# A change to a kernel

A Trainium2 kernel in raw Bass. Each change is traced through the code before it is run; then its result is given, and at the end why.

## The inputs

From the reference program:

~~~python
D_MODEL = 1024
BATCH = 1
SEQ = 256
DEPTH = 1
N_META = 16
S5_GROUP = 16
S5_GROUPS = 32
S5_WIDTH = S5_GROUP * S5_GROUPS
S5_STATE = 64
DT_MIN = 0.001
DT_MAX = 0.1
HG_HEADS = 4
HG_HEAD_DIM = 128
HG_WIDTH = HG_HEADS * HG_HEAD_DIM
CHUNK = 64
N_BRANCH = 2
IN_WIDTH = S5_WIDTH + 4 * HG_WIDTH + N_BRANCH * D_MODEL
IN_SPLITS = (S5_WIDTH, S5_WIDTH + HG_WIDTH, S5_WIDTH + 2 * HG_WIDTH,
             S5_WIDTH + 3 * HG_WIDTH, S5_WIDTH + 4 * HG_WIDTH)
N_EXPERTS = 32
TOP_K = 4
D_EXPERT = D_MODEL
SWIGLU_ALPHA = 1.702
SWIGLU_LIMIT = 7.0
MOE_BLOCK = 256
EPS = 1e-6
kernel_name = "hybrid_s5_hgrn2_moe_meta"
~~~

The reference program's inputs, by name, type and shape:

~~~text
x: float32 [1, 256, 1024]
meta_tokens: float32 [16, 1024]
norm1_gain: float32 [1, 1024]
w_in: float32 [1, 1024, 4608]
s5_lambda_re: float32 [1, 32, 64]
s5_lambda_im: float32 [1, 32, 64]
s5_log_dt: float32 [1, 32]
s5_b_re: float32 [1, 32, 64, 16]
s5_b_im: float32 [1, 32, 64, 16]
s5_c_re: float32 [1, 32, 16, 64]
s5_c_im: float32 [1, 32, 16, 64]
s5_d: float32 [1, 32, 16]
s5_w_glu: float32 [1, 512, 512]
hgrn_lb_logits: float32 [2, 512]
hgrn_norm_gain: float32 [1, 512]
w_branch_s5: float32 [1, 512, 1024]
w_branch_hgrn: float32 [1, 512, 1024]
w_out: float32 [1, 1024, 1024]
norm2_gain: float32 [1, 1024]
w_router: float32 [1, 1024, 32]
b_router: float32 [1, 32]
w_gate_up: float32 [1, 32, 1024, 2048]
b_gate_up: float32 [1, 32, 2048]
w_down: float32 [1, 32, 1024, 1024]
b_down: float32 [1, 32, 1024]
final_norm_gain: float32 [1024]
~~~

## The kernel

This version passes the check below. Parts that the changes do not touch are left out, as marked.

~~~python
from contextlib import ExitStack
import numpy as np
import concourse.bass as bass
from concourse import mybir
F32 = mybir.dt.float32
I32 = mybir.dt.int32
U32 = mybir.dt.uint32
ALU = mybir.AluOpType
ACT = mybir.ActivationFunctionType
AX = mybir.AxisListType.X
P = 128
META, SEQ = 16, 256
TOK = META + SEQ
D = 1024
KD = D // P
W5 = 512
KW = W5 // P
HEADS = 4
STATES = 32 * 64
ST = STATES // P
TT = SEQ // P
E = 32
TOPK = 4
SLOTS = 64
EXTRA = 16
ITEMS = E + EXTRA
PIECES = 12
PC = 2048
EPS = 1e-6
# ... lines 30 to 34 left out
C_ID, C_TRI, C_MASK = 0, P, 2 * P
C_T = C_MASK + len(LEVELS) * 64
C_IE = C_T + TOK
# ... lines 38 to 60 left out
def build(nc, a, out):
    with ExitStack() as ctx:
# ... lines 63 to 69 left out
        xnT = sb("xnT", [P, KD, TOK])
        uT = sb("uT", [P, KW, TOK])
        v_a = sb("v_a", [P, TT, W5])
        v_m = sb("v_m", [META, W5])
        ogT = sb("ogT", [P, KW, SEQ])
        gates = sb("gates", [P, 2 * KD, SEQ])
        w_mix = sb("w_mix", [P, 10240])
        ones = sb("ones", [P, P])
        prow = sb("prow", [32, P])
        pcol = sb("pcol", [P, 32])
# ... lines 80 to 85 stand in the diff
        idx = sb("idx", [1, ITEMS + 2], I32)
        def at(t, lo, *dims):
# ... lines 88 to 95 left out
        ident = cst[:, C_ID:C_ID + P]
        tri = cst[:, C_TRI:C_TRI + P]
        steps = cst[:, C_T:C_T + TOK]
        iota_e = cst[:, C_IE:C_IE + E]
# ... lines 100 to 104 left out
        xmn = ringf[0:META, 4 * PC:4 * PC + D]
        xm = ringf[0:META, 4 * PC + 1024:4 * PC + 1024 + D]
        s5r = at(ringf[0:ST], 4 * PC + 2112, 8, P)
# ... lines 108 to 128 left out
        xs = at(ringf, H0 + 4096, D)
        xs2 = at(ringf, H0 + 5120, D)
        junk = at(ringf, H0 + 6144, 976)
        M0 = B0
        y5 = at(ringf, M0, KW, SEQ)
# ... lines 134 to 143 left out
        qe = at(ringf, M0 + 3072, 1024)
# ... lines 145 to 150 left out
        o2 = at(ringf, M0 + 7232, 1024)
        yh = at(ringf, M0 + 8256, KW, SEQ)
        orn = at(ringf, M0 + 6208, 1024)
        w_out = at(ringf, 0, KD, D)
        mrg = xnT
        w_glu = at(w_mix, 0, KW, W5)
        w_b5 = at(w_mix, 2048, KW, D)
        w_bh = at(w_mix, 6144, KW, D)
        x2 = at(w_mix, 0, TT, D)
        x2T = at(w_mix, 2048, KD, SEQ)
# ... lines 161 to 165 left out
        ysl = at(w_mix, 6656, 512)
        ctr = at(w_mix, 7168, SEQ)
        pick = at(w_mix, 7424, TT, SLOTS)
        pickw = at(w_mix, 7552, TT, 2, SLOTS)
        ohb = at(w_mix, 7808, SLOTS)
        wrt = at(w_mix, 9472, KD, E)
# ... lines 172 to 178 stand in the diff
        mx = [rout[:, 320 + 8 * t:328 + 8 * t] for t in range(TT)]
        nmx = [rout[:, 336 + t:337 + t] for t in range(TT)]
        den = [rout[:, 338 + t:339 + t] for t in range(TT)]
        ixf = [rout[:, 340 + 4 * t:344 + 4 * t] for t in range(TT)]
        cnt, cx, first = (rout[0:E, 348 + j:349 + j] for j in range(3))
        neg = rout[0:E, 352:352 + P]
        oh = rout[0:E, 480:480 + ITEMS]
        ohc = rout[0:E, 528:528 + ITEMS]
        j3 = rout[0:E, 576:624]
        slT = rout[0:E, 640:640 + SEQ]
        wtT = rout[0:E, 896:896 + SEQ]
# ... lines 190 to 196 stand in the diff
                    bz_ready b_turned b_laid c_turned c_laid
                    proj proj_free bu bu_free ph rounded sines scanned xs5 y_add ysum ydone
                    gelu_in gelu_sig g5_ready glu_mm glu_sig f_sig q_sig og_sig f_ready logf
                    kq_ready decay_in decay_out level_in level_mm level_used diag_mm
                    eb_in eb_out kh_in kh_exp kh_ready kh_turned khT_ready st_mm st0_ready st1_ready stot_ready
# ... lines 202 to 208 stand in the diff
            s[n] = sem(n)
        landed = [sem(f"landed{i}") for i in range(PIECES)]
        x_d = a["x"].rearrange("b (t p) d -> p (b t) d", p=P)
# ... lines 212 to 214 left out
        GROUPS = [0, 2, 1, 3, 4, 5, 6, 7, 8]
        NG = len(GROUPS)
        def expert_piece(q, e, i):
            if i < KD:
                src = gu_d[:, bass.ds(e * KD + i, 1), :]
                dst = ring[:, i:i + 1, :]
            else:
                src = dn_d[:, bass.ds(e * KD + 2 * (i - KD), 2), :]
                dst = ring[:, i, :].rearrange("p (a n) -> p a n", a=2)
            q.dma_start(dst, src).then_inc(landed[i], 16)
# ... lines 225 to 231 stand in the diff
                    used += 3 if GROUPS[n - 2] == 3 else 4
                    sp.wait_ge(s["proj"], used)
                g = GROUPS[n]
                sp.dma_start(win[n % 2], win_d[:, :, g * 512:(g + 1) * 512]).then_inc(s["win%d" % (n % 2)], 16)
                if n == 2:
                    sp.dma_start(w_glu, a["s5_w_glu"].rearrange("l (k p) n -> p (l k) n", p=P)).then_inc(s["glu_w"], 16)
                if n == 4:
                    sp.dma_start(w_b5, a["w_branch_s5"].rearrange("l (k p) n -> p (l k) n", p=P)).then_inc(s["branch5_w"], 16)
                if n == 5:
                    sp.dma_start(w_bh, a["w_branch_hgrn"].rearrange("l (k p) n -> p (l k) n", p=P)).then_inc(s["branchh_w"], 16)
# ... lines 242 to 255 stand in the diff
            sp.wait_ge(s["idx_ready"], 1)
            n_items = sp.value_load(idx[0:1, ITEMS:ITEMS + 1], min_val=E, max_val=ITEMS - 1)
            with sp.Fori(1, n_items) as w:
                e = sp.value_load(idx[0:1, bass.ds(w, 1)], min_val=0, max_val=E - 1)
# ... lines 260 to 267 stand in the diff
        def _(pool):
            nc.gpsimd.memset(ones[:, :], 1.0).then_inc(s["ones_set"], 1)
# ... lines 270 to 276 stand in the diff
            n_ach = [0]
            def link(ins):
                n_ach[0] += 1
                ins.then_inc(s["ach"], 1)
                act.wait_ge(s["ach"], n_ach[0])
# ... lines 282 to 294 stand in the diff
            act.dma_start(bre, a["s5_b_re"].rearrange("l (i g) p h -> (g p) (l i) h", g=2)).then_inc(s["bload"], 16)
# ... lines 296 to 301 stand in the diff
            f(s5r[:, 4, :], s5r[:, 2, :], ACT.Exp).then_inc(s["s5r_exp"], 1)
# ... lines 303 to 313 stand in the diff
                f(turns, steps, ACT.Identity, scale=s5c[:, 1, i:i + 1]).then_inc(s["ph"], 1)
            def sines_of(i):
# ... lines 316 to 318 left out
                f(sinT[i % 2], frac[i % 2], ACT.Sin, scale=-TWO_PI)
# ... lines 320 to 322 left out
                f(cosT[i % 2], absf, ACT.Sin, scale=-TWO_PI, bias=zero_c[:, 1:2]).then_inc(s["sines"], 1)
            n_proj = [0]
            def proj_copy(dst, rows=P):
                n = n_proj[0]
# ... lines 327 to 339 stand in the diff
            def next_proj():
                d = dsts.pop(0)
                proj_copy(*d) if isinstance(d, tuple) else proj_copy(d)
            for i in range(ST):
                if i + 1 < ST:
                    sines_of(i + 1)
                if i + 2 < ST:
# ... lines 347 to 349 left out
            f(yt, yt, ACT.Sigmoid, scale=GELU_C).then_inc(s["gelu_sig"], 1)
            act.wait_ge(s["acol"], 1)
            f(small[:, 20:24], small[:, 16:20], ACT.Sigmoid, scale=-1.0).then_inc(s["acol"], 1)
# ... lines 353 to 362 left out
            f(yt, ogT[:, :, :], ACT.Sigmoid).then_inc(s["og_sig"], 1)
# ... lines 364 to 373 left out
                f(dec, dec, ACT.Exp).then_inc(s["decay_out"], 1)
                next_proj()
# ... lines 376 to 384 stand in the diff
            for t in range(TT):
                f(ex[t], lg[t], ACT.Exp, bias=nmx[t]).then_inc(s["exped"], 1)
            act.wait_ge(s["idx_ready"], 1)
            n_items = act.value_load(idx[0:1, ITEMS:ITEMS + 1], min_val=E, max_val=ITEMS - 1)
            def combine_parts(w):
                act.wait_ge(s["ct_mm"], w + 1)
                f(ctr, ps[5][:, 0:SEQ], ACT.Copy).then_inc(s["ct_ready"], 1)
            with act.Fori(0, n_items) as w:
                combine_parts(w)
                act.wait_ge(s["gate_in"], w + 1)
                f(sgm, gt, ACT.Sigmoid, scale=1.702).then_inc(s["gate_sg"], 1)
                act.wait_ge(s["piece_used"], (w + 1) * PIECES)
                f(ysl, ps[4][:, :], ACT.Copy).then_inc(s["ysl_ready"], 1)
# ... lines 398 to 401 left out
        def _(pe):
            def mm(o, l, r, start, stop):
                return nc.tensor.matmul(o, l, r, start=start, stop=stop, skip_group_check=True)
            def tr(o, i, n=P):
                return nc.tensor.transpose(o, i, ident[0:n, 0:n])
            pe.wait_ge(s["consts"], 16)
            pe.wait_ge(s["ones_set"], 1)
            pe.wait_ge(s["rows"], 80)
            tr(ps[6][:, 0:32], prow[:, :], 32).then_inc(s["rows_turned"], 1)
            for t in range(TT):
                pe.wait_ge(s["xs_ready"], t + 1)
                for k in range(KD):
                    last = tr(ps[2 * t + k // 4][:, (k % 4) * P:(k % 4 + 1) * P], (xs, xs2)[t][:, k * P:(k + 1) * P])
                last.then_inc(s["turned_x"], 1)
            pe.wait_ge(s["xs_ready"], 3)
# ... lines 417 to 426 stand in the diff
                if m == 0:
                    pe.wait_ge(s["win%d" % (n % 2)], 16 * (n // 2 + 1))
                q = n_proj[0]
                n_proj[0] += 1
                if q >= 2:
                    pe.wait_ge(s["proj_free"], q - 1)
                for k in range(KD):
                    if g == 3:
                        lo, hi = ((META, META + P), (META + P, TOK), (0, META))[m]
                        last = mm(ps[q % 2][0:hi - lo, :], xnT[:, k, lo:hi], win[n % 2][:, k, :], k == 0, k == KD - 1)
                    else:
                        lo = 0 if g in (0, 2) else META
                        last = mm(ps[q % 2][:, 0:TOK - lo], win[n % 2][:, k, m * P:(m + 1) * P], xnT[:, k, lo:TOK],
                                  k == 0, k == KD - 1)
                last.then_inc(s["proj"], 1)
            def bu(i):
# ... lines 443 to 445 left out
                for c in range(2):
                    last = mm(ps[2 + 2 * (i % 2) + c][:, 0:TOK], blk[r:r + 32, c, i // 4, :], uT[r:r + 32, i // 4, :], True, True)
                last.then_inc(s["bu"], 1)
            def y_of(i):
                pe.wait_ge(s["xs5"], i + 1)
                r, t = 32 * (i % 4), i // 4
                o = ps[6 + t // 2][r:r + 32, (t % 2) * SEQ:(t % 2 + 1) * SEQ]
# ... lines 453 to 460 stand in the diff
                    last = tr(ps[2 + c][:, t * P:(t + 1) * P], bz[:, c, t, :])
            last.then_inc(s["b_turned"], 1)
            for c in range(2):
                for t in range(4):
                    last = tr(ps[4 + c][:, t * P:(t + 1) * P], cz[:, c, t, :])
            last.then_inc(s["c_turned"], 1)
            tiles = [(n, m) for n in range(1, NG) for m in range(3 if GROUPS[n] == 3 else 4)]
            pe.wait_ge(s["b_laid"], 1)
            pe.wait_ge(s["proj_free"], 4)
# ... lines 470 to 479 left out
            pe.wait_ge(s["glu_w"], 16)
# ... lines 481 to 499 left out
            for n, m in enumerate(LEVELS):
                pe.wait_ge(s["level_in"], n + 1)
                if n >= 2:
                    pe.wait_ge(s["level_used"], n - 1)
# ... lines 504 to 521 left out
            for h in range(HEADS):
                for c in range(TT):
                    j = 2 * h + c
                    o = ps[4 + j // 4][:, (j % 4) * P:(j % 4 + 1) * P]
# ... lines 526 to 580 stand in the diff
            last.then_inc(s["tr_mm"], 1)
            pe.wait_ge(s["cnt_ready"], 1)
            mm(ps[2][0:E, 1:2], tri[0:E, 0:E], cx, True, True)
            mm(ps[2][0:1, 2:3], ones[0:E, 0:1], cx, True, True).then_inc(s["start_mm"], 1)
            pe.wait_ge(s["oh_ready"], 1)
            for t in range(TT):
                o = ps[4 + t]
                mm(o[:, 0:ITEMS], slT[:, t * P:(t + 1) * P], oh, True, False)
                mm(o[:, 0:ITEMS], neg, ohc, False, True)
# ... lines 590 to 601 stand in the diff
                    pe.wait_ge(s["xg_ready"], w)
                for k in range(KD):
                    for t in range(TT):
                        last = mm(ps[2][:, k * SLOTS:(k + 1) * SLOTS], x2[:, t, k * P:(k + 1) * P], pick[:, t, :],
                                  k == 0 and t == 0, t == TT - 1)
                last.then_inc(s["gathered"], 1)
            def turn_last(w1):
                pe.wait_ge(s["w_pickw"], w1)
                pe.wait_ge(s["added1"], w1)
# ... lines 611 to 613 left out
            def add_last(w):
                pe.wait_ge(s["ct_ready"], w + 1)
                pe.wait_ge(s["ysl_ready"], w + 1)
# ... lines 617 to 626 left out
            with pe.Fori(0, n_items) as w:
                turn_last(pe.snap(w + 1))
                pe.wait_ge(s["xg_ready"], w + 1)
                pe.wait_ge(s["h_done"], w + 1)
                pe.wait_ge(s["ohb_ready"], w + 1)
# ... lines 632 to 642 left out
                pe.wait_ge(s["h_done"], w + 2)
                for c in range(4):
                    last = tr(ps[3][:, c * P:(c + 1) * P], up[:, c * P:(c + 1) * P])
                last.then_inc(s["h_turned"], 1)
# ... lines 647 to 659 stand in the diff
            add_last(n_items)
        @block.vector
        def _(dve):
            n_dch = [0]
            V = nc.vector
            def link(ins):
                n_dch[0] += 1
                ins.then_inc(s["dch"], 1)
                dve.wait_ge(s["dch"], n_dch[0])
            def tt(o, i0, i1, op):
                return V.tensor_tensor(out=o, in0=i0, in1=i1, op=op)
            def ts(o, i, s1, s2, op0, op1=None):
                return V.tensor_scalar(o, i, s1, s2, op0, op1) if op1 is not None else V.tensor_scalar(o, i, s1, None, op0)
            def stt(o, i0, sc, i1, op0, op1):
                return V.scalar_tensor_tensor(out=o, in0=i0, scalar=sc, in1=i1, op0=op0, op1=op1)
            def wide(col, n):
# ... lines 676 to 682 stand in the diff
            dve.wait_ge(s["s5r_exp"], 1)
            tt(R2(2), R2(0), dt2, MU).then_inc(s["s5r_v"], 1)
            link(tt(R2(3), R2(1), dt2, MU))
            link(ts(R(6), R(3), float(1 / (2 * np.pi)), MAGIC, MU, AD))
            link(ts(R(6), R(6), MAGIC, None, SU))
# ... lines 688 to 693 left out
            ts(R(5), R(5), -0.5, None, ALU.max).then_inc(s["s5r_ang"], 1)
# ... lines 695 to 705 left out
            link(V.reciprocal(q1, q1))
# ... lines 707 to 710 left out
            tt(q2, R(6), R(0), MU)
# ... lines 712 to 743 stand in the diff
            dve.wait_ge(s["bload"], 32)
            dve.wait_ge(s["consts"], 16)
            cr, ci = wide(s5c[:, 2, :], 16), wide(s5c[:, 3, :], 16)
# ... lines 747 to 756 left out
            dve.wait_ge(s["cload"], 32)
# ... lines 758 to 761 left out
            def fraction(i):
# ... lines 763 to 766 left out
                stt(frac[i % 2], rnd, MAGIC, turns, SU, SU).then_inc(s["rounded"], 1)
# ... lines 768 to 804 left out
            dve.wait_ge(s["ysum"], ST)
# ... lines 806 to 811 left out
            tt(yt, yt, y5, MU).then_inc(s["gelu_in"], 1)
            tt(small[:, 16:20], pcol[:, 20:24], pcol[:, 16:20], SU).then_inc(s["acol"], 1)
            dve.wait_ge(s["gelu_sig"], 1)
            tt(g5, y5, yt, MU).then_inc(s["g5_ready"], 1)
# ... lines 816 to 826 left out
            tt(y5, g5, sg, MU).then_inc(s["y5_ready"], 1)
            V.tensor_copy(kc.rearrange("p (a n) -> p a n", a=KW), kT[:, :, META:TOK]).then_inc(s["kq_ready"], 1)
# ... lines 829 to 842 left out
            V.tensor_copy(bc.rearrange("p (a n) -> p a n", a=KW), bT[:, :, META:TOK]).then_inc(s["eb_in"], 1)
# ... lines 844 to 855 left out
            tt(kh, kh, kT[:, :, 0:META + P], MU).then_inc(s["kh_ready"], 1)
            dve.wait_ge(s["eb_out"], 1)
            tt(qe, eb, qT.rearrange("p a b -> p (a b)"), MU).then_inc(s["qe_ready"], 1)
# ... lines 859 to 865 left out
            def level_sum(n):
# ... lines 867 to 869 left out
                ins = tt(tmpl, ps[2 + n % 2][:, :].rearrange("p (a n) -> p a n", a=8), mk, MU)
                ins.then_inc(s["level_used"], 1)
                dve.wait_ge(s["level_used"], n + 1)
                so = stf.rearrange("p (c m) -> p c m", m=2 * m)[:, :, m:2 * m]
                ins = tt(so, so, tmpl.rearrange("p a b -> p (a b)").rearrange("p (c m) -> p c m", m=m), AD)
                if n == len(LEVELS) - 1:
                    ins.then_inc(s["stot_ready"], 1)
# ... lines 877 to 895 left out
            link(V.tensor_copy(st0, ps[6][:, :].rearrange("p (a n) -> p a n", a=4)))
            for h in range(HEADS):
                last = stt(st1[:, h, :], st0[:, h, :], eb[:, h * SEQ + P - 1:h * SEQ + P], ps[7][:, h * P:(h + 1) * P], MU, AD)
# ... lines 899 to 930 stand in the diff
                dve.wait_ge(s["root_out"], 4 + t)
                link(V.reciprocal(small[:, 34 + t:35 + t], small[:, 32 + t:33 + t]))
                ts(x2[:, t, :], x[:, t, :], small[:, 34 + t:35 + t], None, MU).then_inc(s["x2_ready"], 1)
# ... lines 934 to 965 stand in the diff
                ins = stt(cx, cnt, float(SLOTS * j), cx, ALU.is_gt, AD)
                if j == 2:
                    link(ins)
            ins.then_inc(s["cnt_ready"], 1)
            V.memset(neg, -float(SLOTS))
# ... lines 971 to 982 left out
            V.tensor_copy(slT, ps[3][0:E, 0:SEQ])
            V.tensor_copy(wtT, ps[3][0:E, SEQ:2 * SEQ]).then_inc(s["oh_ready"], 1)
            dve.wait_ge(s["item_mm"], 1)
            V.tensor_copy(idx[0:1, 0:ITEMS], ps[6][0:1, 0:ITEMS]).then_inc(s["added0"], 1)
            ts(idx[0:1, ITEMS + 1:ITEMS + 2], ps[2][0:1, 2:3], float(E + 1), None, AD)
# ... lines 988 to 1004 stand in the diff
                return last
            def take_gathered(w):
                dve.wait_ge(s["gathered"], w + 1)
                tt(xgT, ps[2][:, :].rearrange("p (a n) -> p a n", a=KD), wide(gain2, SLOTS), MU).then_inc(s["xg_ready"], 1)
            def add_item(w, t):
# ... lines 1010 to 1012 left out
                last.then_inc(s[("added0", "added1")[t]], 1)
# ... lines 1014 to 1019 stand in the diff
            take_gathered(0)
            with dve.Fori(0, n_items) as w:
                picks(w + 1).then_inc(s["pick_ready"], 1)
                dve.wait_ge(s["piece_used"], w * PIECES + KD)
                ts(gt, ps[0][:, :], LIMIT, None, ALU.min).then_inc(s["gate_in"], 1)
                ts(up, ps[1][:, :], LIMIT, -LIMIT, ALU.min, ALU.max).then_inc(s["w_gate"], 1)
                dve.wait_ge(s["w_gate"], w + 1)
                stt(up, up, 1.0, gt, AD, MU).then_inc(s["w_up"], 1)
# ... lines 1028 to 1034 stand in the diff
                add_item(w, 1)
                dve.wait_ge(s["ct_mm"], w + 1)
                for t in range(TT):
                    for h in range(2):
                        last = ts(pickw[:, t, h, :], iota_s, islot[:, t, bass.ds(w, 1)], iwt[:, t, bass.ds(w, 1)],
# ... lines 1040 to 1045 stand in the diff
            dve.wait_ge(s["lastgain"], 16)
            for t in range(TT):
                link(V.tensor_tensor_reduce(x2[:, t, :], x[:, t, :], x[:, t, :], 1.0, 0.0, MU, AD, small[:, 40 + t:41 + t]))
                ts(small[:, 40 + t:41 + t], small[:, 40 + t:41 + t], 1.0 / D, EPS, MU, AD).then_inc(s["var_in"], 1)
                dve.wait_ge(s["root_out"], 6 + t)
                link(V.reciprocal(small[:, 42 + t:43 + t], small[:, 40 + t:41 + t]))
                stt(x2[:, t, :], x[:, t, :], small[:, 42 + t:43 + t], fgain, MU, MU).then_inc(s["w_last"], 1)
# ... lines 1053 to 1070 left out
~~~

## The check

Each version is built for the chip and then run in the instruction-level simulator with its race detector on. The run must end, and the outputs must be finite and agree with the reference within bounds. A version can fail by a data race, a semaphore race, a deadlock, NaN or inf, wrong values, a read of memory that it has not written, or a refusal by the build. The simulator fills memory that was never written with NaN and refuses most reads of bytes that still belong to an earlier tile. The race detector takes semaphore waits and drains, with what follows from them, as order. Queue order serves between TensorE's matmuls and transposes, except in the row-tile case below; on another engine it does not order a compute instruction's write after an earlier compute instruction's read, whatever the distance. It also counts as data races, when nothing orders them, two engines on one PSUM bank and 32-partition quadrant, reads included; two matmuls from different row tiles of one tiling mode into one bank and quadrant; and two Pool instructions in which different Q7 cores both read or both write the same 16 partitions, the cores being counted from each operand's start partition. A wait on an engine's compute instruction covers its earlier compute instructions. Most reads of SBUF or PSUM bytes last written under another tensor's name are refused, padding included.

## Change 1, to the kernel above

~~~diff
--- before.py
+++ after.py
@@ -80,6 +80,7 @@
         s5c = sb("s5c", [P, 4, ST])
         blk = sb("blk", [P, 4, 4, P])
         small = sb("small", [P, 64])
+        rms = small[:, 48:64]
         zero_c = sb("zero_c", [P, 4])
         rout = sb("rout", [P, 1400])
         ix = sb("ix", [P, TT, 8], U32)
@@ -172,7 +173,7 @@
         brt = w_mix[0:1, 9728:9728 + E]
         gatesf = gates[:, :, :].rearrange("p a b -> p (a b)")
         bgu = gatesf[:, 0:2 * D]
-        bdn = gatesf[0:E, 2 * D:3 * D]
+        bdn = gatesf[:, 2 * D:3 * D]
         fgain = gatesf[:, 3 * D:4 * D]
         ps = [ctx.enter_context(nc.psum_tensor(f"ps{i}", [P, 512], F32)) for i in range(8)]
         lg, ex, mask, slot, wt = ([rout[:, 64 * j + 32 * t:64 * j + 32 * t + E] for t in range(TT)] for j in range(5))
@@ -190,7 +191,7 @@
         islot = at(rout, 1152, TT, ITEMS)
         iwt = at(rout, 1248, TT, ITEMS)
         s = {}
-        for n in """consts xload meta rows s5rows bload cload glu_w branch5_w branchh_w out_w expert_rows
+        for n in """consts xload0 xload1 meta rows s5rows bload cload glu_w branch5_w branchh_w out_w expert_rows
                     router_w router_b lastgain win0 win1 out_stored
                     ones_set xs_ready xs_free turned_x xnT_ready turned_m xmT_ready
                     rows_turned cols_ready s5rows_turned s5cols_ready s5r_exp s5r_ang s5r_sin s5r_v
@@ -202,7 +203,7 @@
                     qe_ready o_mm o2_ready ms_mm yh_ready y5_ready gate_sig br_mm br_free mrg_ready wo_mm
                     h_ready x2_ready x2_turned x2T_ready logit_mm logits_in exped mask_ready
                     rank_mm slot_ready tr_mm cnt_ready start_mm oh_ready item_mm items_ready idx_ready
-                    acc0_mm
+                    rms_out ohb_used diag_ready inv_mm
                     pick_ready gathered xg_ready gate_in gate_sg h_done yT_ready
                     ct_mm ct_ready ysl_ready comb0 comb1 added0 added1 piece_used w_last
                     acol dch ach w_gate w_up pad_zero ohb_ready h_turned hT_ready  w_pickw var_in root_out""".split():
@@ -225,7 +226,15 @@
         block = ctx.enter_context(nc.Block())
         @block.sync
         def _(sp):
-            sp.dma_start(x[:, :, :], x_d).then_inc(s["xload"], 16)
+            for t in range(TT):
+                sp.dma_start(x[:, t, :], x_d[:, t, :]).then_inc(s["xload%d" % t], 16)
+            sp.dma_start(xm[:, :], a["meta_tokens"]).then_inc(s["meta"], 16)
+            pr = lambda n, k: a[n].rearrange("l (k p) -> (l k) p", p=P)
+            sp.dma_start(prow[0:8, :], pr("norm1_gain", 8)).then_inc(s["rows"], 16)
+            sp.dma_start(prow[8:16, :], pr("norm2_gain", 8)).then_inc(s["rows"], 16)
+            sp.dma_start(prow[16:24, :], pr("hgrn_lb_logits", 8)).then_inc(s["rows"], 16)
+            sp.dma_start(prow[24:28, :], pr("hgrn_norm_gain", 4)).then_inc(s["rows"], 16)
+            sp.dma_start(prow[28:32, :], a["s5_d"].rearrange("l (k g) h -> (l k) (g h)", k=4)).then_inc(s["rows"], 16)
             used = 0
             for n in range(NG):
                 if n >= 2:
@@ -242,14 +251,14 @@
             sp.wait_ge(s["proj"], 4 * NG - 1)
             sp.dma_start(w_out, a["w_out"].rearrange("l (k p) n -> p (l k) n", p=P)).then_inc(s["out_w"], 16)
             sp.wait_ge(s["br_mm"], 16)
+            sp.dma_start(wrt, a["w_router"].rearrange("l (k p) n -> p (l k) n", p=P)).then_inc(s["router_w"], 16)
+            sp.dma_start(brt, a["b_router"]).then_inc(s["router_b"], 16)
             for i in range(4, PIECES):
                 expert_piece(sp, 0, i)
             sp.wait_ge(s["mrg_ready"], 4)
             sp.dma_start(bgu[0:E, :], a["b_gate_up"].rearrange("l e n -> (l e) n")).then_inc(s["expert_rows"], 16)
-            sp.dma_start(bdn, a["b_down"].rearrange("l e n -> (l e) n")).then_inc(s["expert_rows"], 16)
+            sp.dma_start(bdn[0:E, :], a["b_down"].rearrange("l e n -> (l e) n")).then_inc(s["expert_rows"], 16)
             sp.dma_start(fgain, a["final_norm_gain"].rearrange("(o n) -> o n", o=1).to_broadcast([P, D])).then_inc(s["lastgain"], 16)
-            sp.dma_start(wrt, a["w_router"].rearrange("l (k p) n -> p (l k) n", p=P)).then_inc(s["router_w"], 16)
-            sp.dma_start(brt, a["b_router"]).then_inc(s["router_b"], 16)
             sp.wait_ge(s["wo_mm"], 4)
             for i in range(4):
                 expert_piece(sp, 0, i)
@@ -260,8 +269,8 @@
                 for i in range(PIECES):
                     sp.wait_ge(s["piece_used"], (w - 1) * PIECES + i + 1)
                     expert_piece(sp, e, i)
-            sp.wait_ge(s["w_last"], TT)
-            for t in range(TT):
+            for t in range(TT):
+                sp.wait_ge(s["w_last"], t + 1)
                 sp.dma_start(out.rearrange("b (t p) d -> p (b t) d", p=P)[:, t, :], x2[:, t, :]).then_inc(s["out_stored"], 16)
             sp.wait_ge(s["out_stored"], 16 * TT)
         @block.gpsimd
@@ -270,7 +279,8 @@
             pool.wait_ge(s["mrg_ready"], 4)
             for q in range(1, 4):
                 nc.gpsimd.memset(ohb[32 * q:32 * q + 32, :], 0.0)
-                last = nc.gpsimd.memset(bgu[32 * q:32 * q + 32, :], 0.0)
+                nc.gpsimd.memset(bgu[32 * q:32 * q + 32, :], 0.0)
+                last = nc.gpsimd.memset(bdn[32 * q:32 * q + 32, :], 0.0)
             last.then_inc(s["pad_zero"], 1)
         @block.scalar
         def _(act):
@@ -282,13 +292,6 @@
             def f(o, i, fn, **k):
                 return nc.scalar.activation(o, i, fn, **k)
             act.dma_start(cst[:, :], a["shape_consts"]).then_inc(s["consts"], 16)
-            act.dma_start(xm[:, :], a["meta_tokens"]).then_inc(s["meta"], 16)
-            pr = lambda n, k: a[n].rearrange("l (k p) -> (l k) p", p=P)
-            act.dma_start(prow[0:8, :], pr("norm1_gain", 8)).then_inc(s["rows"], 16)
-            act.dma_start(prow[8:16, :], pr("norm2_gain", 8)).then_inc(s["rows"], 16)
-            act.dma_start(prow[16:24, :], pr("hgrn_lb_logits", 8)).then_inc(s["rows"], 16)
-            act.dma_start(prow[24:28, :], pr("hgrn_norm_gain", 4)).then_inc(s["rows"], 16)
-            act.dma_start(prow[28:32, :], a["s5_d"].rearrange("l (k g) h -> (l k) (g h)", k=4)).then_inc(s["rows"], 16)
             act.dma_start(s5r[:, 0, :], a["s5_lambda_re"].rearrange("l (i g) p -> (l i) (g p)", g=2)).then_inc(s["s5rows"], 16)
             act.dma_start(s5r[:, 1, :], a["s5_lambda_im"].rearrange("l (i g) p -> (l i) (g p)", g=2)).then_inc(s["s5rows"], 16)
             act.dma_start(small[0:ST, 0:2], a["s5_log_dt"].rearrange("l (i g) -> (l i) g", g=2)).then_inc(s["s5rows"], 16)
@@ -296,6 +299,12 @@
             act.dma_start(bim, a["s5_b_im"].rearrange("l (i g) p h -> (g p) (l i) h", g=2)).then_inc(s["bload"], 16)
             act.dma_start(cn[:, 0], a["s5_c_re"].rearrange("l (t g) h p -> (g h) (l t) p", t=4)).then_inc(s["cload"], 16)
             act.dma_start(cn[:, 1], a["s5_c_im"].rearrange("l (t g) h p -> (g h) (l t) p", t=4)).then_inc(s["cload"], 16)
+            def root(n, v):
+                act.wait_ge(s["var_in"], n)
+                f(v, v, ACT.Sqrt).then_inc(s["root_out"], 1)
+            for t in range(TT):
+                root(1 + t, small[:, 4 + t:5 + t])
+            root(3, small[0:META, 8:9])
             act.wait_ge(s["s5rows"], 48)
             f(small[0:ST, 2:4], small[0:ST, 0:2], ACT.Exp).then_inc(s["s5r_exp"], 1)
             act.wait_ge(s["s5r_v"], 1)
@@ -303,11 +312,6 @@
             act.wait_ge(s["s5r_ang"], 1)
             f(s5r[:, 6, :], s5r[:, 5, :], ACT.Sin, scale=TWO_PI).then_inc(s["s5r_sin"], 1)
             f(s5r[:, 7, :], s5r[:, 5, :], ACT.Sin, scale=TWO_PI / 2).then_inc(s["s5r_sin"], 1)
-            def root(n, v):
-                act.wait_ge(s["var_in"], n)
-                f(v, v, ACT.Sqrt).then_inc(s["root_out"], 1)
-            root(1, small[:, 4:6])
-            root(2, small[0:META, 8:9])
             def turns_of(i):
                 if i >= 1:
                     act.wait_ge(s["rounded"], i)
@@ -327,13 +331,14 @@
                 n_proj[0] += 1
                 act.wait_ge(s["proj"], n + 1)
                 f(dst, ps[n % 2][0:rows, 0:dst.free_size()], ACT.Copy).then_inc(s["proj_free"], 1)
+            for m in range(3):
+                proj_copy(uT[:, m, :])
             act.wait_ge(s["s5cols_ready"], 1)
             act.wait_ge(s["consts"], 16)
             turns_of(0)
             turns_of(1)
-            for m in range(4):
-                proj_copy(uT[:, m, :])
             sines_of(0)
+            proj_copy(uT[:, 3, :])
             dsts = [kT[:, m, :] for m in range(4)] + [qT[:, m, :] for m in range(4)]
             dsts += [v_a[:, 0, :], v_a[:, 1, :], (v_m[:, :], META)] + [ogT[:, m, :] for m in range(4)]
             dsts += [gates[:, m, :] for m in range(16)]
@@ -376,9 +381,17 @@
             while dsts:
                 next_proj()
             act.wait_ge(s["proj_free"], 4 * NG - 1)
-            for b in range(4):
+            def gate_sigmoids(b):
                 f(gates[:, 4 * b:4 * b + 4, :], gates[:, 4 * b:4 * b + 4, :], ACT.Sigmoid).then_inc(s["gate_sig"], 1)
-            root(3, qe)
+            gate_sigmoids(0)
+            gate_sigmoids(1)
+            act.wait_ge(s["o_mm"], 1)
+            for b in range(2):
+                f(o2[:, 512 * b:512 * b + 512], ps[4 + b][:, :], ACT.Square).then_inc(s["o2_ready"], 1)
+            act.wait_ge(s["ms_mm"], 1)
+            f(rms[:, 0:8], ps[7][:, 0:8], ACT.Sqrt, scale=1.0 / P, bias=zero_c[:, 2:3]).then_inc(s["rms_out"], 1)
+            gate_sigmoids(2)
+            gate_sigmoids(3)
             root(4, small[:, 32:33])
             root(5, small[:, 33:34])
             act.wait_ge(s["logits_in"], TT)
@@ -417,10 +430,6 @@
             for k in range(KD):
                 last = tr(ps[5][:, k * META:(k + 1) * META], xmn[:, k * P:(k + 1) * P], META)
             last.then_inc(s["turned_m"], 1)
-            pe.wait_ge(s["s5r_v"], 2)
-            for j, row in enumerate((4, 5, 2, 3)):
-                last = tr(ps[7][:, j * ST:(j + 1) * ST], s5r[:, row, :], ST)
-            last.then_inc(s["s5rows_turned"], 1)
             n_proj = [0]
             def proj_tile(n, m):
                 g = GROUPS[n]
@@ -453,8 +462,13 @@
                 mm(o, blk[:, 2, t, r:r + 32], xre[i % 2][:, META:TOK], True, False)
                 mm(o, blk[:, 3, t, r:r + 32], xim[i % 2][:, META:TOK], False, True).then_inc(s["ysum"], 1)
             pe.wait_ge(s["xnT_ready"], 1)
-            for m in range(4):
+            for m in range(3):
                 proj_tile(0, m)
+            pe.wait_ge(s["s5r_v"], 2)
+            for j, row in enumerate((4, 5, 2, 3)):
+                last = tr(ps[7][:, j * ST:(j + 1) * ST], s5r[:, row, :], ST)
+            last.then_inc(s["s5rows_turned"], 1)
+            proj_tile(0, 3)
             pe.wait_ge(s["bz_ready"], 1)
             for c in range(2):
                 for t in range(4):
@@ -526,55 +540,64 @@
                     mm(o, (st0, st1)[c][:, h, :], qe[:, j * P:(j + 1) * P], j % 4 == 0, False)
                     last = mm(o, v_a[:, c, h * P:(h + 1) * P], stot[:, j, :], False, j % 4 == 3)
             last.then_inc(s["o_mm"], 1)
-            pe.wait_ge(s["o2_ready"], 1)
+            def branch(br, b):
+                w, y = ((w_b5, y5), (w_bh, yh))[br]
+                for j in range(2):
+                    m = 2 * b + j
+                    for k in range(KW):
+                        last = mm(ps[4 * br + b][:, j * SEQ:(j + 1) * SEQ], w[:, k, m * P:(m + 1) * P], y[:, k, :],
+                                  k == 0 and j == 0, k == KW - 1)
+                    last.then_inc(s["br_mm"], 1)
+            pe.wait_ge(s["branch5_w"], 16)
+            pe.wait_ge(s["y5_ready"], 1)
+            pe.wait_ge(s["proj_free"], 4 * NG - 1)
+            pe.wait_ge(s["level_used"], 7)
+            branch(0, 0)
+            pe.wait_ge(s["o2_ready"], 2)
+            for j in range(8):
+                last = mm(ps[7][:, j:j + 1], o2[:, j * P:(j + 1) * P], ones[:, 0:1], j == 0, j == 7)
+            last.then_inc(s["ms_mm"], 1)
+            branch(0, 1)
+            pe.wait_ge(s["diag_ready"], 1)
             for b in range(2):
-                last = mm(ps[6 + b][:, :], ones[:, :], o2[:, 512 * b:512 * b + 512], True, True)
-            last.then_inc(s["ms_mm"], 1)
-            pe.wait_ge(s["branch5_w"], 16)
+                last = mm(ps[6 + b][:, :], ones[:, :], qe[:, 512 * b:512 * b + 512], True, True)
+            last.then_inc(s["inv_mm"], 1)
+            branch(0, 2)
+            branch(0, 3)
             pe.wait_ge(s["branchh_w"], 16)
-            pe.wait_ge(s["y5_ready"], 1)
-            pe.wait_ge(s["proj_free"], 35)
-            pe.wait_ge(s["level_used"], 7)
+            pe.wait_ge(s["yh_ready"], 2)
             for b in range(4):
-                for br, (w, y) in enumerate(((w_b5, y5), (w_bh, yh))):
-                    if b >= 2:
-                        pe.wait_ge(s["br_free"], 2 * (b - 2) + br + 1)
-                    if b == 0 and br == 1:
-                        pe.wait_ge(s["yh_ready"], 1)
-                    for j in range(2):
-                        m = 2 * b + j
-                        for k in range(KW):
-                            last = mm(ps[2 * (b % 2) + br][:, j * SEQ:(j + 1) * SEQ], w[:, k, m * P:(m + 1) * P], y[:, k, :],
-                                      k == 0 and j == 0, k == KW - 1)
-                        last.then_inc(s["br_mm"], 1)
+                branch(1, b)
             pe.wait_ge(s["out_w"], 16)
-            pe.wait_ge(s["mrg_ready"], 4)
             for t in range(TT):
                 for b in range(2):
                     for k in range(KD):
-                        last = mm(ps[4 + 2 * t + b][:, :], mrg[:, k, t * P:(t + 1) * P], w_out[:, k, 512 * b:512 * b + 512],
+                        if t == 0 and b == 0 and k % 2 == 0:
+                            pe.wait_ge(s["mrg_ready"], k // 2 + 1)
+                        last = mm(ps[2 * t + b][:, :], mrg[:, k, t * P:(t + 1) * P], w_out[:, k, 512 * b:512 * b + 512],
                                   k == 0, k == KD - 1)
                     last.then_inc(s["wo_mm"], 1)
             for t in range(TT):
                 pe.wait_ge(s["x2_ready"], t + 1)
                 for k in range(KD):
-                    last = tr(ps[2 * t + k // 4][:, (k % 4) * P:(k % 4 + 1) * P], x2[:, t, k * P:(k + 1) * P])
+                    last = tr(ps[4 + 2 * t + k // 4][:, (k % 4) * P:(k % 4 + 1) * P], x2[:, t, k * P:(k + 1) * P])
                 last.then_inc(s["x2_turned"], 1)
             pe.wait_ge(s["router_w"], 16)
             pe.wait_ge(s["router_b"], 16)
-            for t in range(TT):
-                pe.wait_ge(s["x2T_ready"], t + 1)
-                for k in range(KD):
-                    mm(ps[4 + t][:, 0:E], x2T[:, k, t * P:(t + 1) * P], wrt[:, k, :], k == 0, False)
-                mm(ps[4 + t][:, 0:E], ones[0:1, :], brt, False, True).then_inc(s["logit_mm"], 1)
-            pe.wait_ge(s["mask_ready"], TT)
+            pe.wait_ge(s["x2T_ready"], TT)
+            for k in range(KD):
+                for t in range(TT):
+                    mm(ps[t][:, 0:E], x2T[:, k, t * P:(t + 1) * P], wrt[:, k, :], k == 0, False)
+            for t in range(TT):
+                mm(ps[t][:, 0:E], ones[0:1, :], brt, False, True).then_inc(s["logit_mm"], 1)
+            pe.wait_ge(s["mask_ready"], 1)
             mm(ps[0][:, 0:E], tri, mask[0], True, True)
             mm(ps[1][:, 0:E], tri, mask[1], True, False)
             mm(ps[1][:, 0:E], ones[:, :], mask[0], False, True)
             for t in range(TT):
                 last = mm(ps[2][0:E, 0:1], mask[t], ones[:, 0:1], t == 0, t == TT - 1)
             last.then_inc(s["rank_mm"], 1)
-            pe.wait_ge(s["slot_ready"], TT)
+            pe.wait_ge(s["slot_ready"], 1)
             for t in range(TT):
                 tr(ps[3][0:E, t * P:(t + 1) * P], slot[t])
                 last = tr(ps[3][0:E, (2 + t) * P:(3 + t) * P], wt[t])
@@ -590,12 +613,6 @@
                 mm(o[:, 64:64 + ITEMS], wtT[:, t * P:(t + 1) * P], oh, True, True)
             mm(ps[6][0:1, 0:ITEMS], cst[0:E, C_PI:C_PI + 1], oh, True, True).then_inc(s["item_mm"], 1)
             pe.wait_ge(s["expert_rows"], 32)
-            pe.wait_ge(s["items_ready"], 1)
-            for t in range(TT):
-                for b in range(2):
-                    o = (ps[4], ps[5], ps[0], ps[1])[2 * t + b]
-                    last = mm(o[:, :], wtT[:, t * P:(t + 1) * P], bdn[:, 512 * b:512 * b + 512], True, True)
-            last.then_inc(s["acc0_mm"], 1)
             def gather(w):
                 pe.wait_ge(s["pick_ready"], w + 1)
                 if not isinstance(w, int):
@@ -647,13 +664,16 @@
                 gather(w + 1)
                 pe.wait_ge(s["hT_ready"], w + 1)
                 pe.wait_ge(s["added1"], w + 2)
+                for h in range(2):
+                    last = mm(ps[4][SLOTS * h:SLOTS * (h + 1), :], ohb, bdn[:, 512 * h:512 * h + 512], True, False)
+                last.then_inc(s["ohb_used"], 1)
                 for k in range(KD):
                     if k % 2 == 0:
                         pe.wait_ge(landed[KD + k // 2], 16 * (w + 1))
                     wv = ring[:, KD + k // 2, (k % 2) * D:(k % 2 + 1) * D]
                     for h in range(2):
                         last = mm(ps[4][SLOTS * h:SLOTS * (h + 1), :], hT[:, k % 4, k // 4, :], wv[:, 512 * h:512 * h + 512],
-                                  k == 0, k == KD - 1)
+                                  False, k == KD - 1)
                     if k % 2 == 1:
                         last.then_inc(s["piece_used"], 1)
             turn_last(n_plus)
@@ -676,7 +696,33 @@
                 return col.unsqueeze(2).to_broadcast([col.shape[0], col.shape[1], n])
             MU, AD, SU = ALU.mult, ALU.add, ALU.subtract
             V.memset(zero_c[:, 0:1], 0.0)
+            V.memset(zero_c[:, 2:3], EPS)
             link(V.memset(zero_c[:, 1:2], float(np.float32(np.pi / 2))))
+            for t in range(TT):
+                dve.wait_ge(s["xload%d" % t], 16)
+                link(V.tensor_tensor_reduce((xs, xs2)[t], x[:, t, :], x[:, t, :], 1.0, 0.0, MU, AD, small[:, 4 + t:5 + t]))
+                ts(small[:, 4 + t:5 + t], small[:, 4 + t:5 + t], 1.0 / D, EPS, MU, AD).then_inc(s["var_in"], 1)
+            for t in range(TT):
+                dve.wait_ge(s["root_out"], t + 1)
+                link(V.reciprocal(small[:, 6 + t:7 + t], small[:, 4 + t:5 + t]))
+                ts((xs, xs2)[t], x[:, t, :], small[:, 6 + t:7 + t], None, MU).then_inc(s["xs_ready"], 1)
+            dve.wait_ge(s["meta"], 16)
+            link(V.tensor_tensor_reduce(xmn, xm[:, :], xm[:, :], 1.0, 0.0, MU, AD, small[0:META, 8:9]))
+            ts(small[0:META, 8:9], small[0:META, 8:9], 1.0 / D, EPS, MU, AD).then_inc(s["var_in"], 1)
+            dve.wait_ge(s["root_out"], 3)
+            link(V.reciprocal(small[0:META, 9:10], small[0:META, 8:9]))
+            ts(xmn, xm[:, :], small[0:META, 9:10], None, MU).then_inc(s["xs_ready"], 1)
+            dve.wait_ge(s["rows_turned"], 1)
+            link(V.tensor_copy(pcol[:, :], ps[6][:, 0:32]))
+            gain1, gain2 = pcol[:, 0:8], pcol[:, 8:16]
+            for t in range(TT):
+                dve.wait_ge(s["turned_x"], t + 1)
+                for b in range(2):
+                    tt(xnT[:, 4 * b:4 * b + 4, META + t * P:META + (t + 1) * P],
+                       ps[2 * t + b][:, :].rearrange("p (a n) -> p a n", a=4), wide(gain1[:, 4 * b:4 * b + 4], P), MU)
+            dve.wait_ge(s["turned_m"], 1)
+            tt(xnT[:, :, 0:META], ps[5][:, 0:KD * META].rearrange("p (a n) -> p a n", a=KD), wide(gain1, META), MU)\
+                .then_inc(s["xnT_ready"], 1)
             R = lambda j: s5r[:, j, :]
             R2 = lambda j: s5r[:, j, :].rearrange("p (g n) -> p g n", g=2)
             dt2 = wide(small[0:ST, 2:4], 64)
@@ -712,32 +758,6 @@
             link(tt(q3, R(7), R(1), MU))
             link(tt(q2, q2, q3, SU))
             tt(R(3), q2, q1, MU).then_inc(s["s5r_v"], 1)
-            dve.wait_ge(s["xload"], 16)
-            for t in range(TT):
-                last = V.tensor_tensor_reduce((xs, xs2)[t], x[:, t, :], x[:, t, :], 1.0, 0.0, MU, AD, small[:, 4 + t:5 + t])
-            link(last)
-            ts(small[:, 4:6], small[:, 4:6], 1.0 / D, EPS, MU, AD).then_inc(s["var_in"], 1)
-            dve.wait_ge(s["meta"], 16)
-            link(V.tensor_tensor_reduce(xmn, xm[:, :], xm[:, :], 1.0, 0.0, MU, AD, small[0:META, 8:9]))
-            ts(small[0:META, 8:9], small[0:META, 8:9], 1.0 / D, EPS, MU, AD).then_inc(s["var_in"], 1)
-            dve.wait_ge(s["root_out"], 1)
-            link(V.reciprocal(small[:, 6:8], small[:, 4:6]))
-            for t in range(TT):
-                ts((xs, xs2)[t], x[:, t, :], small[:, 6 + t:7 + t], None, MU).then_inc(s["xs_ready"], 1)
-            dve.wait_ge(s["root_out"], 2)
-            link(V.reciprocal(small[0:META, 9:10], small[0:META, 8:9]))
-            ts(xmn, xm[:, :], small[0:META, 9:10], None, MU).then_inc(s["xs_ready"], 1)
-            dve.wait_ge(s["rows_turned"], 1)
-            link(V.tensor_copy(pcol[:, :], ps[6][:, 0:32]))
-            gain1, gain2 = pcol[:, 0:8], pcol[:, 8:16]
-            for t in range(TT):
-                dve.wait_ge(s["turned_x"], t + 1)
-                for b in range(2):
-                    tt(xnT[:, 4 * b:4 * b + 4, META + t * P:META + (t + 1) * P],
-                       ps[2 * t + b][:, :].rearrange("p (a n) -> p a n", a=4), wide(gain1[:, 4 * b:4 * b + 4], P), MU)
-            dve.wait_ge(s["turned_m"], 1)
-            tt(xnT[:, :, 0:META], ps[5][:, 0:KD * META].rearrange("p (a n) -> p a n", a=KD), wide(gain1, META), MU)\
-                .then_inc(s["xnT_ready"], 1)
             dve.wait_ge(s["s5rows_turned"], 1)
             V.tensor_copy(s5c[:, :, :], ps[7][:, 0:4 * ST].rearrange("p (a n) -> p a n", a=4)).then_inc(s["s5cols_ready"], 1)
             dve.wait_ge(s["s5cols_ready"], 1)
@@ -899,32 +919,33 @@
             last.then_inc(s["st1_ready"], 1)
             dve.wait_ge(s["o_mm"], 1)
             for b in range(2):
-                last = V.tensor_copy(orn[:, 512 * b:512 * b + 512], ps[4 + b][:, :])
-            link(last)
-            tt(o2, orn, orn, MU).then_inc(s["o2_ready"], 1)
-            dve.wait_ge(s["ms_mm"], 1)
+                tt(orn[:, 512 * b:512 * b + 512], ps[4 + b][:, :], ogT[:, 2 * b:2 * b + 2, :].rearrange("p a b -> p (a b)"), MU)
+            def merge(br, b):
+                dve.wait_ge(s["gate_sig"], 2 * br + 2)
+                dve.wait_ge(s["br_mm"], 8 * br + 2 * b + 2)
+                return tt((mrg[:, 2 * b:2 * b + 2, 0:SEQ], gates[:, KD + 2 * b:KD + 2 * b + 2, :])[br],
+                          ps[4 * br + b][:, :].rearrange("p (a n) -> p a n", a=2),
+                          gates[:, br * KD + 2 * b:br * KD + 2 * b + 2, :], MU)
+            link(merge(0, 0))
+            dve.wait_ge(s["rms_out"], 1)
+            link(V.reciprocal(rms[:, 8:16], rms[:, 0:8]))
+            tt(qe.rearrange("p (a n) -> p a n", a=8), wide(rms[:, 8:16], P), ident.unsqueeze(1).to_broadcast([P, 8, P]), MU)\
+                .then_inc(s["diag_ready"], 1)
+            merge(0, 1)
+            dve.wait_ge(s["inv_mm"], 1)
             for b in range(2):
-                last = ts(qe[:, 512 * b:512 * b + 512], ps[6 + b][:, :], 1.0 / P, EPS, MU, AD)
-            last.then_inc(s["var_in"], 1)
-            dve.wait_ge(s["root_out"], 3)
-            link(V.reciprocal(qe, qe))
-            link(tt(orn, orn, qe, MU))
-            tt(yh, orn.rearrange("p (a n) -> p a n", a=KW), ogT[:, :, :], MU).then_inc(s["yh_ready"], 1)
-            dve.wait_ge(s["gate_sig"], 4)
+                tt(yh[:, 2 * b:2 * b + 2, :], orn[:, 512 * b:512 * b + 512].rearrange("p (a n) -> p a n", a=2),
+                   ps[6 + b][:, :].rearrange("p (a n) -> p a n", a=2), MU).then_inc(s["yh_ready"], 1)
+            for b in range(2, 4):
+                merge(0, b)
             for b in range(4):
-                for br in range(2):
-                    dve.wait_ge(s["br_mm"], 4 * b + 2 * br + 2)
-                    ins = tt((mrg[:, 2 * b:2 * b + 2, 0:SEQ], gates[:, KD + 2 * b:KD + 2 * b + 2, :])[br],
-                             ps[2 * (b % 2) + br][:, :].rearrange("p (a n) -> p a n", a=2),
-                             gates[:, br * KD + 2 * b:br * KD + 2 * b + 2, :], MU)
-                    ins.then_inc(s["br_free"], 1)
-                dve.wait_ge(s["br_free"], 2 * b + 2)
+                link(merge(1, b))
                 tt(mrg[:, 2 * b:2 * b + 2, 0:SEQ], mrg[:, 2 * b:2 * b + 2, 0:SEQ], gates[:, KD + 2 * b:KD + 2 * b + 2, :], AD)\
                     .then_inc(s["mrg_ready"], 1)
             for t in range(TT):
                 for b in range(2):
                     dve.wait_ge(s["wo_mm"], 2 * t + b + 1)
-                    last = tt(x[:, t, 512 * b:512 * b + 512], ps[4 + 2 * t + b][:, :], x[:, t, 512 * b:512 * b + 512], AD)
+                    last = tt(x[:, t, 512 * b:512 * b + 512], ps[2 * t + b][:, :], x[:, t, 512 * b:512 * b + 512], AD)
                 link(last)
                 link(V.tensor_tensor_reduce(x2[:, t, :], x[:, t, :], x[:, t, :], 1.0, 0.0, MU, AD, small[:, 32 + t:33 + t]))
                 ts(small[:, 32 + t:33 + t], small[:, 32 + t:33 + t], 1.0 / D, EPS, MU, AD).then_inc(s["var_in"], 1)
@@ -934,32 +955,35 @@
             for t in range(TT):
                 dve.wait_ge(s["x2_turned"], t + 1)
                 for b in range(2):
-                    last = tt(x2T[:, 4 * b:4 * b + 4, t * P:(t + 1) * P], ps[2 * t + b][:, :].rearrange("p (a n) -> p a n", a=4),
+                    last = tt(x2T[:, 4 * b:4 * b + 4, t * P:(t + 1) * P], ps[4 + 2 * t + b][:, :].rearrange("p (a n) -> p a n", a=4),
                               wide(gain2[:, 4 * b:4 * b + 4], P), MU)
                 last.then_inc(s["x2T_ready"], 1)
-            for t in range(TT):
-                dve.wait_ge(s["logit_mm"], t + 1)
-                link(V.tensor_copy(lg[t], ps[4 + t][:, 0:E]))
-                link(V.max(mx[t], lg[t]))
+            both = range(TT)
+            dve.wait_ge(s["logit_mm"], TT)
+            link([V.tensor_copy(lg[t], ps[t][:, 0:E]) for t in both][-1])
+            link([V.max(mx[t], lg[t]) for t in both][-1])
+            for t in both:
                 ts(nmx[t], mx[t][:, 0:1], -1.0, None, MU).then_inc(s["logits_in"], 1)
-                link(V.max_index(ix[:, t, :], mx[t], lg[t]))
-                link(V.tensor_copy(ixf[t], ix[:, t, 0:TOPK]))
-                link(ts(mask[t], iota_e, ixf[t][:, 0:1], None, ALU.is_equal))
-                for k in range(1, TOPK):
-                    ins = stt(mask[t], iota_e, ixf[t][:, k:k + 1], mask[t], ALU.is_equal, AD)
-                    if k < TOPK - 1:
-                        link(ins)
-                ins.then_inc(s["mask_ready"], 1)
-            dve.wait_ge(s["mask_ready"], TT)
+            link([V.max_index(ix[:, t, :], mx[t], lg[t]) for t in both][-1])
+            link([V.tensor_copy(ixf[t], ix[:, t, 0:TOPK]) for t in both][-1])
+            link([ts(mask[t], iota_e, ixf[t][:, 0:1], None, ALU.is_equal) for t in both][-1])
+            for k in range(1, TOPK):
+                last = [stt(mask[t], iota_e, ixf[t][:, k:k + 1], mask[t], ALU.is_equal, AD) for t in both][-1]
+                if k < TOPK - 1:
+                    link(last)
+            last.then_inc(s["mask_ready"], 1)
+            dve.wait_ge(s["mask_ready"], 1)
             dve.wait_ge(s["exped"], TT)
+            link([tt(ex[t], ex[t], mask[t], MU) for t in both][-1])
+            link([V.tensor_reduce(den[t], ex[t], AX, AD) for t in both][-1])
+            link([V.reciprocal(den[t], den[t]) for t in both][-1])
+            for t in both:
+                ts(wt[t], ex[t], den[t], None, MU)
             dve.wait_ge(s["rank_mm"], 1)
-            for t in range(TT):
-                link(tt(ex[t], ex[t], mask[t], MU))
-                link(V.tensor_reduce(den[t], ex[t], AX, AD))
-                link(V.reciprocal(den[t], den[t]))
-                ts(wt[t], ex[t], den[t], None, MU)
-                link(stt(slot[t], mask[t], 4096.0, ps[t][:, 0:E], MU, AD))
-                ts(slot[t], slot[t], -4096.0, None, AD).then_inc(s["slot_ready"], 1)
+            link([stt(slot[t], mask[t], 4096.0, ps[t][:, 0:E], MU, AD) for t in both][-1])
+            for t in both:
+                last = ts(slot[t], slot[t], -4096.0, None, AD)
+            last.then_inc(s["slot_ready"], 1)
             link(V.tensor_copy(cnt, ps[2][0:E, 0:1]))
             link(ts(cx, cnt, float(SLOTS), None, ALU.is_gt))
             for j in (2, 3):
@@ -988,17 +1012,8 @@
             ts(idx[0:1, ITEMS:ITEMS + 1], ps[2][0:1, 2:3], float(E), None, AD).then_inc(s["idx_ready"], 1)
             for t in range(TT):
                 V.tensor_copy(islot[:, t, :], ps[4 + t][:, 0:ITEMS])
-                last = V.tensor_copy(iwt[:, t, :], ps[4 + t][:, 64:64 + ITEMS])
-            last.then_inc(s["items_ready"], 1)
-            dve.wait_ge(s["items_ready"], 1)
-            V.memset(ysl, 0.0).then_inc(s["ysl_ready"], 1)
-            V.memset(pickw, 0.0).then_inc(s["w_pickw"], 1)
-            dve.wait_ge(s["acc0_mm"], 1)
-            for t in range(TT):
-                for b in range(2):
-                    o = (ps[4], ps[5], ps[0], ps[1])[2 * t + b]
-                    last = tt(x[:, t, 512 * b:512 * b + 512], o[:, :], x[:, t, 512 * b:512 * b + 512], AD)
-                last.then_inc(s[("added1", "h_done")[t]], 1)
+                V.tensor_copy(iwt[:, t, :], ps[4 + t][:, 64:64 + ITEMS]).then_inc(s[("h_done", "added1")[t]], 1)
+            dve.wait_ge(s["added1"], 1)
             def picks(w):
                 for t in range(TT):
                     last = ts(pick[:, t, :], iota_s, islot[:, t, bass.ds(w, 1)], None, ALU.is_equal)
@@ -1014,6 +1029,8 @@
             def expert_of(w):
                 return V.tensor_copy(ohb[0:E, :], oh[:, bass.ds(w, 1)].to_broadcast([E, SLOTS]))
             picks(0).then_inc(s["pick_ready"], 1)
+            V.memset(ysl, 0.0).then_inc(s["ysl_ready"], 1)
+            V.memset(pickw, 0.0).then_inc(s["w_pickw"], 1)
             dve.wait_ge(s["pad_zero"], 1)
             expert_of(0).then_inc(s["ohb_ready"], 1)
             n_items = dve.value_load(idx[0:1, ITEMS:ITEMS + 1], min_val=E, max_val=ITEMS - 1)
@@ -1028,7 +1045,6 @@
                 dve.wait_ge(s["w_up"], w + 1)
                 dve.wait_ge(s["gate_sg"], w + 1)
                 tt(up, up, sgm, MU).then_inc(s["h_done"], 1)
-                expert_of(w + 1).then_inc(s["ohb_ready"], 1)
                 add_item(w, 0)
                 dve.wait_ge(s["h_turned"], w + 1)
                 V.tensor_copy(hT, ps[3][:, :].rearrange("p (a b c) -> p a b c", a=4, b=2)).then_inc(s["hT_ready"], 1)
@@ -1040,6 +1056,8 @@
                                   ALU.is_equal, MU)
                 last.then_inc(s["w_pickw"], 1)
                 take_gathered(w + 1)
+                dve.wait_ge(s["ohb_used"], w + 1)
+                expert_of(w + 1).then_inc(s["ohb_ready"], 1)
             add_item(n_items, 0)
             add_item(n_items, 1)
             dve.wait_ge(s["added1"], n_items + 2)
~~~

### Trace

1. Hunks in order.
 - `rms = small[:, 48:64]`; `bdn` widened to 128 partitions.
 - Semaphores `xload0/1`, `rms_out`, `ohb_used`, `diag_ready`, `inv_mm` come in; `acc0_mm` goes.
 - SP: x is loaded in two DMAs, meta and the five row loads move from ACT, router loads move to after `br_mm` 16, and stores go per t.
 - Pool: `bdn[32q:32q+32]` is zeroed too.
 - ACT: roots 1 to 3 come first, three `uT` copies move ahead of `s5cols_ready`, and gate sigmoids are split around two Squares of `ps[4]`, `ps[5]` and a Sqrt of `ps[7]`.
 - PE: s5r transposes move between projection tiles 2 and 3; branches use `ps[4*br+b]`; the mean square is eight one-column matmuls; a diagonal matmul writes `ps[6]`, `ps[7]`; wo uses `ps[0..3]`, x2 transposes `ps[4..7]`, logits `ps[0..1]`; the down bias joins `ps[4]`.
 - DVE: RMS precedes s5r, normalisation and merge are rewritten, routing is batched, `acc0` is removed and `expert_of` moves to the loop's end.

2. Start-up counters. `var_in` is raised for t=0, t=1 and meta, giving 1, 2, 3. ACT runs `root(1 + t, ...)` and `root(3, ...)`; DVE waits `root_out` 1, 2, 3. The two x2 roots then use 4 and 5, with `root_out` `4 + t`, and the final pair uses `6 + t`. The removed qe root was one count and the split adds one, so the counts agree. `rows` still totals 5*16 = 80.

3. Does the moved s5r work deadlock? DVE reaches `s5r_exp` only after `xnT_ready`, which needs PE transposes, `xs_ready` 3 and ACT's three roots; none of those needs s5r. ACT then does the s5r exponentials and sines with DVE and reaches its three copies. PE tile q=2 waits `proj_free` 1, which ACT gives. PE then waits `s5r_v` 2, turns the rows into `ps[7]`, and runs tile q=3 after `proj_free` 2. ACT passes `s5cols_ready`, then `turns_of(1)` needs `rounded` 1. Formerly that wait also stood before any `uT` copy; now it stands behind the first three, and nothing ahead of `fraction(0)` needs the fourth. The waits within `sines_of` are left out; nothing printed forms a cycle.

4. Router loads after `br_mm` 16: `wrt` at 9472 lies in `w_bh` (6144 to 10240). `branch(0, 0..3)` raises 8 and `branch(1, 0..3)` another 8, so 16 means every read of `w_bh` is complete. Closed by that wait.

5. `bdn` rows 32 to 127: is anything unwritten read? Pool zeroes them and `bgu`'s rows, and the last memset raises `pad_zero`. DVE waits that before `expert_of(0)`, and PE waits `ohb_ready` before use; `expert_rows` 32 covers rows 0 to 31. All of it follows `mrg_ready` 4, after which gates are no longer read.

6. The attention output, by engine. PE ends with `last.then_inc(s["o_mm"], 1)`, having written `ps[4]` and `ps[5]`. On ACT: `act.wait_ge(s["o_mm"], 1)`, then `f(o2[:, 512 * b:512 * b + 512], ps[4 + b][:, :], ACT.Square)`. On DVE: `dve.wait_ge(s["o_mm"], 1)`, then `tt(orn[:, 512 * b:512 * b + 512], ps[4 + b][:, :], ogT...)`. For b=0 both read `ps[4]`, all 128 partitions; for b=1 both read `ps[5]`.
 Is there an order between the two engines? ACT's preceding work is `gate_sigmoids(0)` and `(1)`, raising `gate_sig` to 2. DVE first waits on `gate_sig` inside `merge(0, 0)`, after both `orn` products; and that count is reached before the Squares anyway. `o2_ready` is waited on by PE alone. DVE first waits on `rms_out` later still. In the other direction, ACT's next wait is `ms_mm`, after the Squares. So neither read precedes the other by any wait. The PSUM page of the Trainium skill says ScalarE and VectorE reading one bank and quadrant together raises a collision, reads against reads included. The check counts it as a data race.

7. The old code is a useful comparison: only DVE read `ps[4 + b]` there, copying to `orn` and squaring from SBUF. The second reader is new with this change.

8. Later banks. `branch(0, 0)` in `ps[0]` follows `proj_free` 35, and banks 2 and 3 follow `level_used` 7. `branch(1, 0)` rewrites `ps[4]` after `yh_ready` 2, behind DVE's reads and, through `rms_out` and `o2_ready`, ACT's. The eight `ps[7]` columns start only at j=0; the rest find clear bits and overwrite. ACT reads `ps[7]` after `ms_mm`; PE rewrites it only after `diag_ready`, which follows `rms_out`. wo uses `ps[0..3]` after the merges: the t=0, b=0 trip collects `mrg_ready` 1 to 4 over k, so bank 0 is started after `mrg_ready` 1, behind merge(0,0). Banks 1 to 3 follow `mrg_ready` 4.

9. Values of the normalisation: rms is sqrt(sum/128 + EPS), `zero_c[:, 2:3]` being EPS set at the start; its reciprocal times ident, multiplied by ones, broadcasts the token's factor over partitions. Gating before scaling commutes. The arithmetic is right.

10. The expert loop. For w=0, DVE gives `pick_ready` 2, `h_done` 2, `hT_ready` 1, `added1` 2, and waits `gathered` 2; PE does `gather(w + 1)` before the bias matmuls, so that is met. PE raises `ohb_used` 1, DVE then writes `ohb` for item 1 and raises `ohb_ready` 2, which PE awaits in trip 1. A middle trip repeats with w added. On the last trip `expert_of(n_items)` reads column at most 47 of 48. The bias starts `ps[4]` with start True in each 64-partition half, and the down sums go on with False. Weighted by `pickw`, it replaces `acc0`. `h_done` and `added1` still get one initial count each; `added1` 1 covers both `ps[4]` and `ps[5]` copies.

11. Weighing: the counters, aliases, expert loop and banks traced outside step 6 show no fault. The unordered ACT and DVE reads of `ps[4]` and `ps[5]` exist on every schedule, since no wait chain joins them, and they are met before the expert part. The forecast is a data race reported on a PSUM bank.

Verdict before the run: it fails with a data race (chance of passing: 4 in 100).

### Result

The version failed with a data race.

~~~text
PsumBankConflict: PSUM bank conflict (core 0): Activation READ(ps4) and the earlier DVE READ(ps4) both use PSUM bank 4, partitions 0-31, and nothing orders them: the earlier instruction is DVE instruction #416 and engine Activation is only synchronized with DVE instructions through #415.
Prior Instruction I-2243 : DVE TensorTensor wait:S[o_mm]>=1 out=[dt.float32@ring_set+18496:[[24576, 128], [1, 512]]] in=[dt.float32@ps4_set:[[512, 128], [1, 512]], dt.float32@ogT_set:[[1024, 128], [1, 512]]] op=AluOpType.mult 
Current Instruction I-536 : ACT Activation wait:S[o_mm]>=1 out=[dt.float32@ring_set+19520:[[24576, 128], [1, 512]]] in=[dt.float32@ps4_set:[[512, 128], [1, 512]], 0, 1, 0] func=ActivationFunctionType.Square  update:S[o2_ready]++1
~~~

## Trying a fix

Step 6 found this: I-536, the Square on ACT, and I-2243, the TensorTensor on DVE, wait only for `o_mm`. ACT knows DVE through #415, not #416. One read of each bank must follow the other; `o2_ready` already counts the Squares, bank by bank.

~~~diff
--- before.py
+++ after.py
@@ -920,4 +920,5 @@
             dve.wait_ge(s["o_mm"], 1)
             for b in range(2):
+                dve.wait_ge(s["o2_ready"], b + 1)
                 tt(orn[:, 512 * b:512 * b + 512], ps[4 + b][:, :], ogT[:, 2 * b:2 * b + 2, :].rearrange("p a b -> p (a b)"), MU)
             def merge(br, b):
~~~

DVE reads `ps[4]` after the first Square and `ps[5]` after the second, so both conflicts close. The Squares wait for nothing that DVE does after `o_mm`, so no cycle appears. `o2_ready` ends at 2; its second count is ordered after the first on ACT, and no total changes. The remaining risk is a later fault that the first report hid, in the rewritten routing or expert loop; the printed waits there look complete. Chance of passing: 84 in 100.

The patched version passed the check.

The run confirms that the simulator reports neither the PSUM conflict nor any later fault in the rewritten routing and expert loop; the patched version was not run on a chip. The patch cures the fault. It gives up DVE's product running beside ACT's Square of the same bank, and DVE's products now also come after ACT's first two gate sigmoids. DVE may still read `ps[4]` while ACT reads `ps[5]`.

## Why change 1 failed

The rule comes from the check's statement, which counts two engines on one PSUM bank and quadrant as a race when nothing orders them, reads included. The PSUM page of the Trainium skill says the same of the hardware.

Before the change DVE alone read the attention output from these banks, and the squaring was done from SBUF.

A run on the chip could go wrong if the reads overlap in time: the page reports error 1004 and mostly wrong data for colliding readers.

The trace in hindsight. The forecast was right. Step 6 decided it: it quoted both reads, checked `gate_sig`, `o2_ready` and `rms_out` for an ordering wait, and found none. Its "all 128 partitions" agrees with the operands, while the message reports the first quadrant. Step 7 correctly says DVE alone read these banks at that point before; ACT's reads of `ps[4]` and `ps[5]` in the expert loop are older than the change. Step 3 rested partly on left-out lines, the waits within `sines_of`, and said so. Its start-up doubt is settled for the simulator: the same lines stand in the patched version, whose run ended. The counts in steps 2, 8 and 10 agree with that pass.

To carry over. When a change lets two engines access one PSUM bank and 32-partition quadrant, reads included, look for semaphore waits or drains, direct or through another engine, that order the two accesses; a shared wait on the matmul that filled the bank does not order two readers against each other.
